# Two-layer transformer trunk with mixer, cross-attention, dense and expert feed-forward

A Trainium2 kernel in Tile, and a series of changes to it. Each change is traced through the code, then its result is given.

The kernel carries two 128-token tiles through a mixer, cross-attention and a feed-forward in each of two layers; the second feed-forward routes tokens to eight experts. Weights arrive as 8 KiB-per-partition chunks on the SP queue, and `half` splits each half chunk into a high part on ACT and a low part, mostly on DVE, so that PE can form three products per operand pair in PSUM banks. In `experts` a step projects gate and up weights for one place, then runs the down products of the step before, while `aside` hands out one small job after each `work`. Tags such as `raw`, `whi`, `w4` and `r8` are rings of a fixed number of slots, each slot going to a tile at its first write, in code order per tag. Blocks under `manual_schedule` keep ACT and DVE in code order, and the scheduler adds the semaphores.

## The inputs

The reference program's inputs, by name, type and shape:

~~~text
x: float32 [1, 256, 1024]
mem: float32 [1, 256, 1024]
norm_mem: float32 [1024]
norm_mix: float32 [2, 1024]
w_in: float32 [2, 1024, 3584]
pool_mix: float32 [2, 4, 128, 128]
pool_scale: float32 [2, 512]
sgu_ln_g: float32 [2, 512]
sgu_ln_b: float32 [2, 512]
w_spatial: float32 [2, 4, 128, 128]
b_spatial: float32 [2, 4, 128]
w_branch_a: float32 [2, 512, 1024]
w_branch_b: float32 [2, 512, 1024]
w_out: float32 [2, 1024, 1024]
norm_xattn: float32 [2, 1024]
w_xq: float32 [2, 1024, 1024]
w_xkv: float32 [2, 1024, 2048]
w_xo: float32 [2, 1024, 1024]
norm_ffn: float32 [2, 1024]
w_ff_gu: float32 [1, 1024, 5632]
w_ff_down: float32 [1, 2816, 1024]
w_router: float32 [1, 1024, 8]
w_moe_gu: float32 [1, 8, 1024, 7168]
w_moe_down: float32 [1, 8, 3584, 1024]
norm_final: float32 [1024]
~~~

## The kernel

This version passes the check below. Parts that the changes do not touch are left out, as marked.

~~~python
from contextlib import ExitStack
import numpy as np
import concourse.bass as bass
import concourse.tile as tile
from concourse import mybir
from concourse.bass import ds
from concourse._compat import with_exitstack
F32 = mybir.dt.float32
F32R = mybir.dt.float32r
I32 = mybir.dt.int32
U32 = mybir.dt.uint32
AF = mybir.ActivationFunctionType
ALU = mybir.AluOpType
AX = mybir.AxisListType
PSUM = bass.MemoryType.PSUM
D = 1024
T = 256
NT = 2
KB = 8
DEPTH = 2
HEADS = 4
D_FF = 2816
NE = 8
D_FE = 3584
EPS = 1e-6
WINDOWS = (2, 4, 8, 16)
BIG = 4096.0
NJ = D_FF // 256
EJ = D_FE // 512
EC = 6 * EJ
C_BAND = 0
C_FIRST = C_BAND + 512
C_OFF = C_FIRST + 512
C_END = C_OFF + 64
K_PART = 128
K_RANK = 129
K_LESS = 137
K_END = 145
S_WSP = 0
S_MIX = 512
S_END = 1024
S_LN = S_END
V_SCALE = 0
V_BSP = 4
V_END = 8
BACC = {"dynamic_dma_scratch_size": 1024}
LOOK_FIRST = 3
LOOK = 2
LOOK_PHASE = 2
SPARE = {15: "r8", 17: "w4"}
WEIGHT_BUFS = {"raw": 15, "whi": 4, "wlo": 4}
ACT_BUFS = {"w4": 2, "w2": 9, "r8": 4, "sel": 2}
SPLIT = ((0, 0), (0, 1), (1, 0))
RANK = (-1, 4, 0, 1, 5, 2, 6, 3)
NARROW = (1, 4, 6)
FEW = 4
LAST = ((0, 0, (0, 1)), (0, 1, (0, 1)), (1, 0, (0, 1)), (1, 1, (0,)), (1, 1, (1,)))
def nothing():
    pass
class Trunk:
    def __init__(self, ctx, tc, a, out):
        self.tc, self.nc, self.a, self.out = tc, tc.nc, a, out
        ep = ctx.enter_context
        self.cp = ep(tc.tile_pool(name="const", bufs=1))
        self.wp = Slots(ep(tc.tile_pool(name="weights", bufs=1)), WEIGHT_BUFS)
        self.ap = Slots(ep(tc.tile_pool(name="act", bufs=1)), ACT_BUFS)
        self.sp = ep(tc.tile_pool(name="small", bufs=4))
        self.pp = ep(tc.tile_pool(name="psum", bufs=8, space=PSUM))
        self.cst = self.cp.tile([128, K_END], F32, name="cst")
        self.x = [self.cp.tile([128, D], F32, name=f"x{t}") for t in range(NT)]
        self.pending = []
        self.fetched = None
        self.nhalf = self.cp.tile([128, NT], F32, name="nhalf")
        head = self.cp.tile([128, 128 + KB], F32, name="head")
        self.head, self.ident, self.mem_g = head, head[:, :128], head[:, 128:]
        self.scl = self.cp.tile([128, DEPTH * V_END], F32, name="scl")
        mem_r = self.cp.tile([128, NT], F32, name="mem_r")
        self.mem_r = [mem_r[:, t:t + 1] for t in range(NT)]
    def bank(self):
        return self.pp.tile([128, 512], F32, name="bank", tag="bank")
    def small(self, n, dt=F32):
        return self.sp.tile([128, n], dt, name=f"small{n}", tag=f"small{n}{dt}")
    def fetch(self, src, tag="raw"):
        if tag == "w4":
            raw = [self.ap.tile([128, 1024], F32, name="raw", tag=tag) for _ in range(2)]
            for h in range(2):
                self.fetched = self.nc.sync.dma_start(raw[h], src[:, h * 1024:(h + 1) * 1024])
            return raw
        raw = (self.wp if tag == "raw" else self.ap).tile([128, 2048], F32, name="raw", tag=tag)
        self.fetched = self.nc.sync.dma_start(raw, src)
        return [raw[:, :1024], raw[:, 1024:]]
    def half(self, r, pool=False):
        hi = self.wp.tile([128, 2, 512], F32R, name="whi")
        lo = self.wp.tile([128, 2, 512], F32R, name="wlo")
        h2 = hi.rearrange("p a b -> p (a b)")
        i = self.nc.scalar.activation(h2, r, AF.Copy)
        engine = self.nc.gpsimd if pool else self.nc.vector
        j = engine.tensor_tensor(lo.rearrange("p a b -> p (a b)"), r, h2.bitcast(F32), op=ALU.subtract)
        self.halved = i, j
        return hi, lo
    def weights(self, src):
        raw = self.fetch(src)
        return [self.half(raw[0]), self.half(raw[1])]
    def products(self, terms, first, last, late=None):
        mm = self.nc.tensor.matmul
        seen = set()
        for ps, a, w in terms:
            for v in a:
                mm(ps, v, w[0], start=first and id(ps) not in seen, stop=False)
                seen.add(id(ps))
        def low():
            left = [id(ps) for ps, _, _ in terms]
            for ps, a, w in terms:
                left.remove(id(ps))
                mm(ps, a[0], w[1], start=False, stop=last and id(ps) not in left)
        if late is None:
            low()
        else:
            for f in late:
                f()
            late[:] = [low]
    def split(self, hi, lo, src, engine=None):
        self.nc.scalar.activation(hi, src, AF.Copy)
        (engine or self.nc.vector).tensor_tensor(lo, src, hi.bitcast(F32), op=ALU.subtract)
    def accumulate(self, ps, lhs, halves, k0=0, first=True, last=True):
        for j, (hi, lo) in enumerate(halves):
            self.products([(ps, lhs(k0 + 2 * j + i), (hi[:, i], lo[:, i])) for i in range(2)],
                          first and j == 0, last and j == len(halves) - 1)
            if j == min(1, len(halves) - 1):
                self.flush()
        return ps
    def block(self, lhs, w, i, nchunk, ahead=None):
        stream = ahead or Stream(self, [w[c] for c in range(i * nchunk, (i + 1) * nchunk)])
        def one(t):
            return self.accumulate(self.bank(), lhs[t], stream.take(2 * nchunk))
        return [lambda: one(0), lambda: one(1)]
    def rstd(self, ms, r=None, n=1):
        v = self.small(n)
        self.nc.gpsimd.tensor_scalar_add(v, ms, EPS)
        r = self.small(n) if r is None else r
        self.nc.gpsimd.tensor_tensor(r, v, self.nhalf[:, :n], op=ALU.pow)
        return r
    def gain(self, row, g=None):
        g = self.wp.tile([128, 2048], F32, name="gain", tag="raw")[:, :D] if g is None else g
        with self.tc.issue_after(self.fetched.ins) if self.fetched else ExitStack():
            self.nc.sync.dma_start(g, bass.AP(tensor=row.tensor, offset=row.offset, ap=[[0, 128], [1, D]]))
        return g
    def rms(self, pool, x, g):
        nc = self.nc
        hn = pool.tile([128, D], F32, name="hn", tag="w4")
        ms = self.small(1)
        nc.scalar.activation(hn, x, AF.Square, scale=1.0 / 32.0, accum_out=ms)
        r = self.rstd(ms)
        nc.vector.scalar_tensor_tensor(hn, x, r, g, op0=ALU.mult, op1=ALU.mult)
        return hn
    def new_t(self, pool, tag="r8"):
        v = pool.tile([128, 2, KB, 128], F32R, name="tsplit", tag=tag)
        return v[:, 0], v[:, 1]
    def transpose_half(self, src, q, dst, scale=None):
# ... lines 160 to 167 left out
        else:
            self.nc.scalar.activation(h, ps, AF.Copy, scale=scale)
            self.nc.vector.scalar_tensor_tensor(l, ps, scale, h.bitcast(F32), op0=ALU.mult, op1=ALU.subtract)
    def transposed(self, pool, src, tag="r8"):
        dst = self.new_t(pool, tag)
        for q in range(2):
            self.transpose_half(src, q, dst)
        return self.by_block(*dst)
    @staticmethod
    def by_block(hi, lo):
        return lambda k: (hi[:, k], lo[:, k])
    @staticmethod
    def by_cols(hi, lo, t):
        return lambda k: (hi[:, k, t * 128:(t + 1) * 128], lo[:, k, t * 128:(t + 1) * 128])
    def residual(self, ps, t, n):
        xs = self.x[t][:, n * 512:(n + 1) * 512]
        self.nc.vector.tensor_tensor(xs, xs, ps, op=ALU.add)
    def mixer_params(self, l):
        nc, a, P = self.nc, self.a, self.ap
        prm = self.wp.tile([128, 2048], F32, name="prm", tag="raw")
# ... lines 188 to 191 left out
        wsp = P.tile([128, 4, 128], F32, name="wsp", tag="w2")
# ... lines 193 to 196 left out
    def mixer(self, l, h, m, ahead):
        nc, a, P = self.nc, self.a, self.ap
        w = a["w_in"][l]
        def act(ps, func, name, scale=1.0):
            s = P.tile([128, 512], F32, name=name, tag="w2")
            nc.scalar.activation(s, ps, func, scale=scale)
            return s
# ... lines 204 to 208 left out
        c = self.wp.tile([128, 2048], F32, name="bands", tag="raw")
# ... lines 210 to 226 left out
        asp = P.tile([128, 2, 4, T], F32R, name="asp", tag="r8")
# ... lines 228 to 272 left out
        ssp = P.tile([128, 2, 4, T], F32R, name="ssp", tag="r8")
# ... lines 274 to 283 left out
        def turn(t, q):
            if q == 0:
                mt.append(self.new_t(P))
            self.transpose_half(m[t], q, mt[t], 0.5)
# ... lines 288 to 317 left out
    def to_fp32_transposed(self, ps, dst, scale):
        s = self.ap.tile([128, 512], F32, name="td", tag="w2")
        self.nc.scalar.activation(s, ps, AF.Copy, scale=scale)
        def turn():
            pt = self.bank()
            for i in range(4):
                self.nc.tensor.transpose(pt[:, i * 128:(i + 1) * 128], s[:, i * 128:(i + 1) * 128], self.ident)
            self.split(*dst, pt.rearrange("p (a b) -> p a b", a=4))
        self.pending.append(turn)
    def flush(self):
        todo, self.pending = self.pending, []
        for f in todo:
            f()
    def keys(self, l, n, ahead=None, first=None):
        def one(t, f, then):
            ps = f() if first is None or t else first
            then()
            if (n, t) == (0, 0):
                self.kt = [self.wp.tile([128, KB, 256], F32R, name="kt", tag="raw") for _ in range(2)]
            self.to_fp32_transposed(ps, [k[:, 4 * n:4 * n + 4, t * 128:(t + 1) * 128] for k in self.kt], self.mem_r[t])
        fs = self.block(self.mem_t, self.a["w_xkv"][l], n, 2, ahead)
        return [lambda then=nothing: one(0, fs[0], then), lambda then=nothing: one(1, fs[1], then)]
    def values(self, l, n):
        def one(t, f, then):
            ps = f()
            then()
            if (n, t) == (0, 0):
                self.v = [self.wp.tile([128, NT, D], F32R, name="v", tag="raw") for _ in range(2)]
            hi, lo = [v[:, t, n * 512:(n + 1) * 512] for v in self.v]
            self.nc.scalar.activation(hi, ps, AF.Copy, scale=self.mem_r[t])
            self.nc.vector.scalar_tensor_tensor(lo, ps, self.mem_r[t], hi.bitcast(F32), op0=ALU.mult, op1=ALU.subtract)
        fs = self.block(self.mem_t, self.a["w_xkv"][l], 2 + n, 2)
        return [lambda then=nothing: one(0, fs[0], then), lambda then=nothing: one(1, fs[1], then)]
    def attend(self, q, hp, prs):
        nc, P = self.nc, self.ap
        s = P.tile([128, 512], F32, name="td", tag="w2")
# ... lines 354 to 358 left out
        qt = [P.tile([128, 4, 128], F32R, name="qt", tag="w2") for _ in range(2)]
# ... lines 360 to 372 left out
        pr = P.tile([128, 512], F32, name="pr", tag="w2")
# ... lines 374 to 384 left out
    def mix_values(self, hp, prs, ot):
        nc, P = self.nc, self.ap
        prt = []
        for i in range(2):
# ... lines 389 to 393 left out
            prt.append([P.tile([128, 2, T], F32R, name="prt", tag="w2") for _ in range(2)])
# ... lines 395 to 407 left out
    def attention(self, l, h, fill, ahead, rest=False):
        a, P = self.a, self.ap
        fill = list(fill)
        ot, ch, prs = [], {}, [[], []]
        def start(hp, t, f):
            ps = f()
            ch[hp, t] = self.attend(ps, hp, prs[hp])
            next(ch[hp, t])
        def step(*which):
            for c in which:
                next(ch[c])
        def filler():
            if fill:
                fill.pop(0)()
        q0 = self.block(h, a["w_xq"][l], 0, 2, ahead)
        q1 = self.block(h, a["w_xq"][l], 1, 2)
        out = self.out_proj(lambda t: self.by_cols(*ot, t), a["w_xo"][l])
        start(0, 0, q0[0])
        start(0, 1, q0[1])
        step((0, 0))
        start(1, 0, q1[0])
        step((0, 0), (0, 1))
        start(1, 1, q1[1])
        step((0, 1), (1, 0))
        ot += [P.tile([128, KB, T], F32R, name="ot", tag="r8") for _ in range(2)]
        mix = [self.mix_values(hp, prs[hp], ot) for hp in range(2)]
        filler()
        next(mix[0])
        step((1, 0), (1, 1))
        filler()
        while len(fill) > 1:
            filler()
        next(mix[0])
        step((1, 1))
        filler()
        out(0, 0)
        next(mix[1])
        out(1, 0)
        next(mix[1])
        if not rest:
            for n in range(2):
                out(0, 1, (n,))
                out(1, 1, (n,))
            return
        out(0, 1)
        return lambda *which: out(1, 1, *which)
    def gate(self, pool, g, u, n):
        s = pool.tile([128, n * 128], F32, name="sg", tag="w2")
        self.nc.scalar.activation(s, g, AF.Silu)
        self.nc.vector.tensor_tensor(s, s, u, op=ALU.mult)
        return s
    def turn(self, pool, s, n):
        ps = self.bank()
        for i in range(n):
            self.nc.tensor.transpose(ps[:, i * 128:(i + 1) * 128], s[:, i * 128:(i + 1) * 128], self.ident)
        hi = pool.tile([128, n, 128], F32R, name="hghi", tag="w2")
        lo = pool.tile([128, n, 128], F32R, name="hglo", tag="w2")
        self.split(hi.rearrange("p a b -> p (a b)"), lo.rearrange("p a b -> p (a b)"), ps[:, :n * 128])
        return hi, lo
    def dense_ffn(self, l, h, ahead):
        a, P = self.a, self.ap
        y = [[self.bank() for _ in range(2)] for _ in range(NT)]
        def down(j, hg):
            halves = self.weights(a["w_ff_down"][l // 2][j])
            for t in range(NT):
# ... lines 473 to 490 left out
    def moe(self, l, last):
# ... lines 492 to 495 left out
        wg = P.tile([128, KB * NE + KB], F32, name="wr", tag="w2")
        wr, gc = wg[:, :KB * NE].rearrange("p (k e) -> p k e", e=NE), wg[:, KB * NE:]
        nc.sync.dma_start(wr, a["w_router"][li].rearrange("p (k e) -> p k e", e=NE))
        nc.sync.dma_start(gc, a["norm_ffn_c"][l])
        nc.vector.tensor_tensor(wr, wr, gc[:, :, None].to_broadcast([128, KB, NE]), op=ALU.mult)
        tri = P.tile([128, 2, 128], F32R, name="tri", tag="w2")
        tri, ones = tri[:, 0], tri[:, 1]
        nc.vector.tensor_scalar(tri, iota, self.cst[:, K_PART:K_PART + 1], None, op0=ALU.is_gt)
        nc.vector.tensor_scalar(ones, iota, 0.0, None, op0=ALU.is_ge)
        xs = [P.tile([128, D], F32, name="xs", tag="w4") for _ in range(NT)]
        g = self.gain(a["norm_ffn"][l], xs[1])
        htd = [P.tile([128, 2, D], F32R, name="htd", tag="r8") for _ in range(NT)]
        rs = P.tile([128, NT], F32, name="rs")
        rs = [rs[:, t:t + 1] for t in range(NT)]
        ms = [self.small(1) for _ in range(NT)]
        route = P.tile([128, NT, 4 * NE], F32, name="route", tag="w2")
        mx = [route[:, t, :NE] for t in range(NT)]
        ix = [P.tile([128, NE], U32, name=f"ix{t}") for t in range(NT)]
        fx = [route[:, t, NE:NE + 2] for t in range(NT)]
        oh = [route[:, t, 2 * NE:].rearrange("p (a e) -> p a e", a=2) for t in range(NT)]
        mask = [P.tile([128, NE], F32R, name=f"mask{t}") for t in range(NT)]
        table, placed = [P.tile([128, 6, NE], F32, name=n) for n in ("table", "placed")]
        pos, comb = [table[:, t] for t in range(NT)], [table[:, NT + t] for t in range(NT)]
        count = P.tile([128, 1 + NE], I32, name="count")
        base = table[:, 2 * NT + 1]
        shift = P.tile([128, 128], F32R, name="shift")
        nc.vector.tensor_scalar(shift, iota, self.cst[:, K_PART:K_PART + 1], -64.0, op0=ALU.subtract, op1=ALU.is_equal)
        hts = P.tile([128, NT, KB, 128], F32, name="ht", tag="r8")
        def scaled(t, n):
            cs = slice(n * 512, (n + 1) * 512)
            nc.vector.tensor_tensor(xs[t][:, cs], self.x[t][:, cs], g[:, cs], op=ALU.mult)
        def factor(t):
            nc.scalar.activation(htd[t][:, 0], self.x[t], AF.Square, scale=1.0 / 32.0, accum_out=ms[t])
            self.rstd(ms[t], rs[t])
        def high(t):
            nc.scalar.activation(htd[t][:, 0], xs[t], AF.Copy, scale=rs[t])
        def low(t, cs=slice(0, D)):
            nc.vector.scalar_tensor_tensor(htd[t][:, 1, cs], xs[t][:, cs], rs[t], htd[t][:, 0, cs].bitcast(F32),
                                           op0=ALU.mult, op1=ALU.subtract)
        def flip(t, q, scalar):
# ... lines 536 to 540 left out
            if scalar:
                nc.scalar.activation(hq, ps, AF.Copy)
            else:
                nc.vector.tensor_copy(hq, ps)
        def logits(t, ps, q):
            for k in range(4 * q, 4 * q + 4):
                nc.tensor.matmul(ps[:, :8 * NE], hts[:, t, k], wr[:, k, None, :].to_broadcast([128, 8, NE]),
                                 start=k == 0, stop=k == KB - 1)
        def top(t, ps):
            nc.vector.max(mx[t], ps[:, :NE])
# ... lines 551 to 556 left out
        def place(t, ps):
            nc.vector.tensor_tensor(pos[t], pos[t], ps[:, :NE], op=ALU.add)
        def choose(pcol, places=(0,)):
            s = P.tile([128, len(places), 128], F32R, name="sel")
            for i, p in enumerate(places):
                if p in NARROW:
                    nc.vector.tensor_scalar(s[:, i].rearrange("p (a b) -> p a b", a=2),
                                            iota[:, None, :64].to_broadcast([128, 2, 64]), pcol[:, i:i + 1], None,
                                            op0=ALU.is_equal)
                else:
                    nc.vector.tensor_scalar(s[:, i], iota, pcol[:, i:i + 1], None, op0=ALU.is_equal)
            return s
        def spans(places):
            if places[0] in NARROW:
                return [slice(0, 64), slice(64, 192)], slice(64, 256)
            ends = [128 * i + (64 if p in NARROW else 128) for i, p in enumerate(places)]
            return [slice(128 * i, e) for i, e in enumerate(ends)], slice(0, ends[-1])
        def collect(ps, ks, t, v, sel, places=(0,)):
            w = 512 // len(ks)
            cols = spans(places)[1]
            moving = sel.rearrange("p n s -> p (n s)")[:, cols]
            for i, k in enumerate(ks):
                nc.tensor.matmul(ps[:, i * w:i * w + cols.stop - cols.start], htd[t][:, v, k * 128:(k + 1) * 128],
                                 moving, start=t == 0 and i == 0, stop=t == NT - 1 and i == len(ks) - 1)
        def gathered(ps, ks, v, xg, places=(0,)):
            p = ps.rearrange("p (k c) -> p k c", k=len(ks))
            for x, cols in zip(xg, spans(places)[0]):
                dst = x[v][:, ks[0]:ks[-1] + 1] if len(x) == 2 else x[0][:, ks[0]:ks[-1] + 1, 64 * v:64 * v + 64]
                if v == 0:
                    nc.scalar.activation(dst, p[:, :, cols], AF.Copy)
                else:
                    nc.vector.tensor_copy(dst, p[:, :, cols])
        def slot_tiles(places):
            res = []
            for p in places:
                if p in NARROW:
                    res.append([P.tile([128, KB, 128], F32R, name="xg", tag="w4")])
                else:
                    x = P.tile([128, 2, KB, 128], F32R, name="xg", tag="r8")
                    res.append([x[:, v] for v in range(2)])
            return res
        def slots(sel, n):
            ps = self.bank()
            for e in range(n):
                for t in range(NT):
                    o = (NT * e + t) * 128
                    nc.tensor.transpose(ps[:, o:o + 128], sel[t][:, e].bitcast(F32), self.ident)
            st = P.tile([128, n, T], F32R, name="selt", tag="w2")
            nc.vector.tensor_copy(st, ps[:, :n * T].rearrange("p (n t) -> p n t", n=n))
            return [st[:, e] for e in range(n)]
        def prepare(places, res):
            p0 = places[0]
            sel = [choose(placed[:, t, p0:p0 + len(places)], places) for t in range(NT)]
            yield
            yield
            xg = slot_tiles(places)
            yield from gather(sel, xg, places)
            res += zip(xg, [[st] for st in slots(sel, len(places))])
        def gather(sel, xg, places=(0,)):
            n = len(xg)
            for k in range(0, KB, 4 // n):
                ks = list(range(k, k + 4 // n))
                for v in range(2):
                    ps = self.bank()
                    for t in range(NT):
                        collect(ps, ks, t, v, sel[t], places)
                    gathered(ps, ks, v, xg, places)
                    yield
        def up(src, j, xg):
            g = self.accumulate(self.bank(), xg, self.weights(src(6 * j)) + self.weights(src(6 * j + 1)))
            u = self.accumulate(self.bank(), xg, self.weights(src(6 * j + 2)) + self.weights(src(6 * j + 3)))
            return self.gate(P, g, u, 4)
        def down(src, j, hg, y):
            halves = self.weights(src(6 * j + 4)) + self.weights(src(6 * j + 5))
            for i, (hi, lo) in enumerate(halves):
                self.products([(y[n], (hg[0][:, i], hg[1][:, i]), (hi[:, n], lo[:, n])) for n in range(2)],
                              j == 0 and i == 0, j == EJ - 1 and i == 3)
        def scatter(y, st, ccol, n, whole=False):
            ys = []
            if whole:
                st = st.bitcast(F32)
            def parts():
                for _ in range(1 if whole else 2):
                    ys.append(P.tile([128, 512], F32 if whole else F32R, name="ysplit", tag="w2"))
                if whole:
                    nc.scalar.activation(ys[0], y[n], AF.Copy)
                else:
                    self.split(ys[0], ys[1], y[n])
            def add(t):
                ps = self.bank()
                for v in range(len(ys)):
                    nc.tensor.matmul(ps, st[:, t * 128:(t + 1) * 128], ys[v], start=v == 0, stop=v == len(ys) - 1)
                x = self.x[t][:, n * 512:(n + 1) * 512]
                nc.vector.scalar_tensor_tensor(x, ps, ccol[t], x, op0=ALU.mult, op1=ALU.add)
            return [parts] + [lambda t=t: add(t) for t in range(NT)]
        def scatter_all(y, st, ccol):
            fs = [scatter(y, st, ccol, n) for n in range(2)]
            for i in range(1 + NT):
                for f in fs:
                    f[i]()
        def down_last(srcs, hg, late, y, st, ccol):
            srcs = [s.rearrange("p (i n c) -> p i n c", i=2, n=2) for s in srcs]
            raws = [self.wp.tile([128, 4, 512], F32, name="raw", tag="raw") for _ in range(2)]
            for n, c, i in LAST:
                nc.sync.dma_start(raws[n][:, 2 * c + i[0]:2 * c + i[-1] + 1], srcs[c][:, i[0]:i[-1] + 1, n])
            w = [[], []]
            def part(n, m, engine=None):
                k = len(w[n])
                hi, lo = [self.wp.tile([128, m, 512], F32R, name=v) for v in ("whi", "wlo")]
                self.split(hi, lo, raws[n][:, k:k + m], engine)
                w[n] += [(hi[:, i], lo[:, i]) for i in range(m)]
            def mul(n, *ks):
                self.products([(y[n], (hg[0][:, k], hg[1][:, k]), w[n][k]) for k in ks], False, ks[-1] == 3, late)
            fs = [scatter(y, st[0], ccol, n, n == 1) for n in range(2)]
            part(0, 2)
            part(0, 2)
            mul(0, 0, 1)
            part(1, 2)
            mul(0, 2, 3)
            part(1, 1, nc.gpsimd)
            part(1, 1)
            mul(1, 0, 1)
            fs[0][0]()
            mul(1, 2)
            mul(1, 3)
            late[0]()
            fs[0][1]()
            fs[1][0]()
            fs[0][2]()
            self.finish_squares(0)
            for f in fs[1][1:]:
                f()
            self.finish_squares(1)
            self.finish_rows()
        def gates():
# ... lines 692 to 712 left out
            more = P.tile([128, m, m], F32, name="more", tag="w2")
# ... lines 714 to 717 left out
            at = P.tile([128, m, m], F32, name="at", tag="w2")
# ... lines 719 to 721 left out
            each = P.tile([128, 6, m, m], F32, name="each", tag="w2")
            nc.vector.tensor_tensor(each, at[:, None].to_broadcast([128, 6, m, m]),
                                    table[:, :, None, 1:].to_broadcast([128, 6, m, m]), op=ALU.mult)
            nc.vector.tensor_reduce(placed[:, :, 1:], each, axis=AX.X, op=ALU.add)
            nc.vector.tensor_copy(placed[:, :, 0], table[:, :, 0])
            yield
            nc.vector.tensor_scalar(base[:, 1:], rank, float(FEW), -64.0, op0=ALU.is_ge, op1=ALU.mult)
            nc.vector.memset(base[:, :1], 0.0)
            used, most = self.small(NE), self.small(1)
            nc.vector.tensor_tensor(used, placed[:, 2 * NT], self.cst[:, K_LESS:K_LESS + NE], op=ALU.add)
            nc.vector.tensor_reduce(most, used, axis=AX.X, op=ALU.max)
            nc.vector.tensor_copy(count[:, :1], most)
            nc.vector.tensor_copy(count[:, 1:], placed[:, 2 * NT + 1])
        steps = [(p, j) for p in range(NE) for j in range(EJ)]
        order = []
        for i, (p, j) in enumerate(steps):
            order += [(p, 6 * j + c) for c in range(4)]
            if i:
                p, j = steps[i - 1]
                order += [(p, 6 * j + c) for c in (4, 5)]
        first = []
        def chunk(p, c):
            if p == 0:
                return w_moe[c]
            if not first:
                first.extend(nc.values_load(count[0:1, 1 + q:2 + q], engines=[mybir.EngineType.SP], min_val=0,
                                            max_val=(NE - 1) * EC) for q in range(1, NE))
            return w_moe[ds(first[p - 1] + c, 1)].rearrange("a p c -> p (a c)")
        with tc.manual_schedule(engines={mybir.EngineType.DVE, mybir.EngineType.Activation}):
            feed = Stream(self, [lambda o=o: chunk(*o) for o in order], LOOK_FIRST, spare=SPARE, tail=True)
            scaled(0, 0)
            scaled(0, 1)
            factor(0)
            last((0,))
            flip(0, 0, True)
            flip(0, 1, False)
# ... lines 758 to 760 left out
            feed.take(2, True)
            last((1,), (0,))
            lg = [self.bank() for _ in range(NT)]
            logits(0, lg[0], 0)
            logits(0, lg[0], 1)
            top(0, lg[0])
            last((1,), (1,))
            flip(1, 0, True)
            pp = [self.bank() for _ in range(NT)]
# ... lines 770 to 772 left out
            flip(1, 1, True)
            sel = [choose(pos[0][:, 0:1])]
            scaled(1, 1)
            low(0)
# ... lines 777 to 780 left out
            for k, v, ps in bank[:3]:
                collect(ps, range(k, k + 4), 0, v, sel[0])
            top(1, lg[1])
            feed.take(3, True)
            nc.tensor.matmul(pp[1][:, :NE], tri, mask[1], start=False, stop=True)
            for k, v, ps in bank[3:]:
                collect(ps, range(k, k + 4), 0, v, sel[0])
            place(1, pp[1])
            sel.append(choose(pos[1][:, 0:1]))
            high(1)
            xg = slot_tiles((0,))
            low(1, slice(0, 512))
            for k, v, ps in bank[:3]:
                collect(ps, range(k, k + 4), 1, v, sel[1])
            for k, v, ps in bank[:2]:
                gathered(ps, range(k, k + 4), v, xg)
            low(1, slice(512, D))
            for k, v, ps in bank[2:]:
                if k:
                    collect(ps, range(k, k + 4), 1, v, sel[1])
                gathered(ps, range(k, k + 4), v, xg)
            gate = gates()
# ... lines 803 to 809 left out
        with tc.If(n > 128):
            for _ in self.finish_start():
                pass
            with tc.For_i(0, NE, 1) as e:
                src = lambda i: w_moe[ds(e * EC + i, 1)].rearrange("a p c -> p (a c)")
                for more in range(2):
                    pc, cc = [], []
                    for t in range(NT):
# ... lines 818 to 823 left out
                        nc.vector.tensor_copy(c1, comb[t][:, ds(e, 1)])
                        pc.append(p1)
                        cc.append(c1)
                    sel = [choose(p) for p in pc]
                    st = slots(sel, 1)[0]
                    xg = slot_tiles((0,))
                    for _ in gather(sel, xg):
                        pass
                    xg = self.by_block(*xg[0])
                    y = [self.bank() for _ in range(2)]
                    for j in range(EJ):
                        down(src, j, self.turn(P, up(src, j, xg), 4), y)
                    scatter_all(y, st, cc)
# ... lines 837 to 839 left out
    def experts(self, feed, steps, xg, st, prepare, scatter, gate, placed, shift, down_last, end):
        P, nc = self.ap, self.nc
        nxt = [(xg, [])]
        nxt_st = nxt[0][1]
        aside = [lambda: nxt_st.extend(st())]
        late = []
        def work(terms, first, last, late=None):
            hi, lo = feed.next()
            self.products([t(hi, lo) for t in terms], first, last, late)
            if aside:
                f = aside[0]
                if callable(f):
                    aside.pop(0)()
                elif next(f, self) is self:
                    aside.pop(0)
        def project(ps, x, then=nothing):
            for i in range(4):
                work([lambda hi, lo, k=k: (ps, [v[:, 2 * i + k] for v in x], (hi[:, k], lo[:, k])) for k in range(2)],
                     i == 0, i == 3)
                if i == 1:
                    then()
            return ps
        def down(j, hg, y, part, late=None):
            for i in part:
                work([lambda hi, lo, n=n: (y[n], [v[:, i] for v in hg], (hi[:, n], lo[:, n])) for n in range(2)],
                     j == 0 and i == 0, j == EJ - 1 and i == 3, late)
        def folding(ps):
            low = P.tile([128, 512], F32R, name="fold", tag="w2")
            nc.scalar.activation(low, ps, AF.Copy)
            return lambda: nc.tensor.matmul(ps, shift, low, start=False, stop=True, skip_group_check=True)
        def wide(s, hg):
            hg += self.turn(P, s, 4)
        def narrow(s, hg):
            ps = self.bank()
            for i in range(4):
                nc.tensor.transpose(ps[:, i * 128:(i + 1) * 128], s[:, i * 128:(i + 1) * 128], self.ident)
            both = P.tile([128, 4, 128], F32R, name="hg", tag="w2")
            p = ps.rearrange("p (a b) -> p a b", a=4)
            self.split(both[:, :, :64], both[:, :, 64:], p[:, :, :64])
            hg.append(both)
        last = None
        for e, j in steps:
            few = e in NARROW
            if j == 0:
                cur = nxt.pop(0)
                feed.look = LOOK if e else LOOK_FIRST
            x = cur[0]
            s = P.tile([128, 512], F32, name="sg", tag="w2")
            hg = []
            g = project(self.bank(), x)
            if few:
                fold = folding(g)
                def folded(g=g, s=s, fold=fold):
                    fold()
                    nc.scalar.activation(s, g, AF.Silu)
                u = project(self.bank(), x, folded)
                fold = folding(u)
            else:
                nc.scalar.activation(s, g, AF.Silu)
                u = project(self.bank(), x)
                nc.vector.tensor_tensor(s, s, u, op=ALU.mult)
            if last:
                down(*last, range(0, 2))
                if few:
                    fold()
                    nc.vector.tensor_tensor(s, s, u, op=ALU.mult)
                else:
                    wide(s, hg)
                down(*last, range(2, 4), late if (e, j) == (NE - 1, EJ - 1) else None)
                if few:
                    narrow(s, hg)
            else:
                aside += [nothing] * 2 + [lambda s=s, hg=hg: wide(s, hg)]
            if j == 0:
                if last:
                    aside += self.scattering(scatter, *ends)
                y = [self.bank() for _ in range(2)]
                ends = y, cur[1], [placed[:, NT + t, e:e + 1] for t in range(NT)]
            if (e, j) == (0, 1):
                aside.append(gate)
            if j == (2 if e else 4) and e % 2 == 0 and e + 1 < NE:
                aside.append(prepare(range(e + 1, min(e + 3, NE)), nxt))
            if (e, j) == (NE - 1, 2):
                aside.append(self.finish_start())
            last = j, hg, y
        down_last(end(), hg, late, *ends)
    def scattering(self, scatter, y, st, ccol):
        fs = [scatter(y, st[0], ccol, n) for n in range(2)]
        res = [fs[0][0], fs[1][0]]
        for f in fs[0][1:] + fs[1][1:]:
            res += [f, nothing, nothing]
        return res
    def finish_start(self):
        nc, P = self.nc, self.ap
        self.g = P.tile([128, D], F32, name="gain", tag="w4")
        row = P.tile([1, D], F32, name="row", tag="w4")
        nc.sync.dma_start(row, self.a["norm_final"].rearrange("(a d) -> a d", a=1))
        ones = P.tile([1, 128], F32R, name="ones", tag="sel")
        nc.vector.tensor_scalar(ones, self.cst[0:1, :128], 0.0, None, op0=ALU.is_ge)
        xg = P.tile([128, NT, D], F32, name="xg", tag="r8")
        self.xg = [xg[:, t] for t in range(NT)]
        self.ms = [self.small(NT) for _ in range(2)]
        yield
        for n in range(2):
            cs = slice(n * 512, (n + 1) * 512)
            hi, lo = [P.tile([1, 512], F32R, name="grow", tag="w2") for _ in range(2)]
            self.split(hi, lo, row[:, cs], nc.gpsimd)
            yield
            yield
            ps = self.bank()
            nc.tensor.matmul(ps, ones, hi, start=True, stop=False)
            nc.tensor.matmul(ps, ones, lo, start=False, stop=True)
            nc.scalar.activation(self.g[:, cs], ps, AF.Copy)
            yield
    def finish_squares(self, n):
        nc = self.nc
        cs = slice(n * 512, (n + 1) * 512)
        for t in range(NT):
            sq = self.ap.tile([128, 512], F32, name="sq", tag="w2")
            nc.scalar.activation(sq, self.x[t][:, cs], AF.Square, scale=1.0 / 32.0, accum_out=self.ms[n][:, t:t + 1])
            if n == 0:
                nc.gpsimd.tensor_tensor(self.xg[t][:, cs], self.x[t][:, cs], self.g[:, cs], op=ALU.mult)
# ... lines 962 to 975 left out
    def run(self):
        self.nc.vector.memset(self.nhalf, -0.5)
        self.layers()
    def load(self):
        nc, a, P = self.nc, self.a, self.ap
        nc.sync.dma_start(self.head, a["head"])
        mem = P.tile([128, NT, D], F32, name="mem", tag="r8")
        mg = P.tile([128, NT, D], F32, name="mg", tag="r8")
        ms = [mem[:, t] for t in range(NT)]
        nc.sync.dma_start(ms[0], a["mem"][:128])
        raw = self.wp.tile([128, 2048], F32, name="raw", tag="raw")
        raw = [[raw[:, :1024], raw[:, 1024:]]]
        for h in range(2):
            nc.sync.dma_start(raw[0][h], a["w_xkv"][0][0][:, h * 1024:(h + 1) * 1024])
        nc.sync.dma_start(ms[1], a["mem"][128:])
        raw.append(self.fetch(a["w_xkv"][0][1]))
        dst = [self.new_t(self.wp, "raw") for _ in range(NT)]
        self.mem_t = [self.by_block(*d) for d in dst]
        def factor(t):
            v = self.small(1)
            nc.scalar.activation(mg[:, t], ms[t], AF.Square, scale=1.0 / 32.0, accum_out=v)
            self.rstd(v, self.mem_r[t])
# ... lines 998 to 1007 left out
        with self.tc.manual_schedule(engines={mybir.EngineType.DVE, mybir.EngineType.Activation}):
            factor(0)
            fs = [turn(0, 0), turn(0, 1)]
            fs[0]()
            halves = [self.half(raw[0][0])]
            fs[1]()
            halves.append(self.half(raw[0][1]))
            ps = self.accumulate(self.bank(), self.mem_t[0], halves, 0, True, False)
            factor(1)
            halves.append(self.half(raw[1][0]))
            halves.append(self.half(raw[1][1]))
            fs = [turn(1, 0), turn(1, 1)]
            fs[0]()
# ... lines 1021 to 1025 left out
    def normed(self, row, fill, ahead=None):
        g = self.gain(row)
        hn = [self.rms(self.ap, x, g) for x in self.x]
        res = []
        with ExitStack() as order:
            def split_ahead():
                ahead.take(LOOK_PHASE)
                for i in self.halved:
                    order.enter_context(self.tc.issue_after(i.ins))
            for t in range(NT):
                if t < len(fill):
                    fill[t](split_ahead if t == len(fill) - 1 and ahead else nothing)
                res.append(self.transposed(self.ap, hn[t]))
        return res, hn
    def layers(self):
        nc, a = self.nc, self.a
# ... lines 1042 to 1046 left out
        def ahead(w):
            return Stream(self, [w[0], w[1]])
# ... lines 1049 to 1051 left out
        s = ahead(a["w_xq"][0])
        h, _ = self.normed(a["norm_xattn"][0], k[0, 1], s)
        self.attention(0, h, v[0, 0] + v[0, 1], s)
        s = ahead(a["w_ff_gu"][0])
        h, _ = self.normed(a["norm_ffn"][0], k[1, 0], s)
        self.dense_ffn(0, h, s)
        s = ahead(a["w_in"][1])
        h, m = self.normed(a["norm_mix"][1], k[1, 1], s)
        self.mixer(1, h, m, s)
        s = ahead(a["w_xq"][1])
        h, _ = self.normed(a["norm_xattn"][1], v[1, 0], s)
        self.moe(1, self.attention(1, h, v[1, 1], s, True))
class Stream:
    def __init__(self, trunk=None, chunks=(), look=0, got=(), spare={}, tail=False):
        self.trunk, self.got, self.raw = trunk, list(got), None
        self.look, self.tail, self.used = look, tail, 0
        self.todo = [(c, h, spare.get(i, "raw")) for i, c in enumerate(chunks) for h in range(2)]
    def take(self, n, pool=False):
        while len(self.got) < n:
            src, h, tag = self.todo.pop(0)
            if h == 0:
                self.raw = self.trunk.fetch(src() if callable(src) else src, tag)
            self.got.append(self.trunk.half(self.raw[h], pool or self.tail and not self.todo))
        return self.got[:n]
    def next(self):
        self.used += 1
        ahead = min(self.used + self.look, len(self.got) + len(self.todo))
        return self.take(ahead)[self.used - 1]
class Slots:
    def __init__(self, pool, bufs):
        self.pool, self.bufs = pool, bufs
    def tile(self, shape, dt, name=None, tag=None):
        return self.pool.tile(shape, dt, name=name, tag=tag or name, bufs=self.bufs.get(tag or name, 1))
@with_exitstack
def trunk_kernel(ctx: ExitStack, tc: tile.TileContext, a, out: bass.AP):
    Trunk(ctx, tc, a, out).run()
def _moving(w):
    k, n = w.shape
    return w.reshape(k // 512, 4, 128, n // 512, 512).transpose(3, 0, 2, 1, 4).reshape(-1, 128, 2048)
def _moving_k(w):
    k, n = w.shape
    return w.reshape(k // 512, 4, 128, n // 512, 512).transpose(0, 3, 2, 1, 4).reshape(-1, 128, 2048)
def _rows(w):
    return w.reshape(w.shape[0] // 256, 2, 128, D).transpose(0, 2, 1, 3).reshape(-1, 128, 2048)
# ... lines 1096 to 1107 left out
def _counts():
    i = np.arange(128, dtype=np.float32)
    less = [64.0 if p in NARROW else 0.0 for p in range(NE)]
    row = np.concatenate([i, [0.0], RANK, less]).astype(np.float32)
    c = np.tile(row, (128, 1))
    c[:, K_PART] = i
    return c
def _layout(i):
    i = {k: np.asarray(v) for k, v in i.items()}
    r = {"x": i["x"][0], "mem": i["mem"][0], "cst": _counts(), "bands": _bands(), "norm_final": i["norm_final"],
         "head": np.concatenate([np.eye(128, dtype=np.float32), i["norm_mem"].reshape(KB, 128).T], axis=1)}
    for n in ("norm_mix", "norm_xattn", "norm_ffn"):
        r[n] = i[n]
# ... lines 1121 to 1128 left out
    for gu, dn in zip(i["w_moe_gu"], i["w_moe_down"]):
        m = np.empty((NE, EJ, 6, 128, 2048), gu.dtype)
        for e in range(NE):
            m[e, :, 0:2] = _moving(gu[e][:, :D_FE]).reshape(EJ, 2, 128, 2048)
            m[e, :, 2:4] = _moving(gu[e][:, D_FE:]).reshape(EJ, 2, 128, 2048)
            m[e, :, 4:6] = _rows(dn[e]).reshape(EJ, 2, 128, 2048)
        moe.append(m.reshape(NE * EC, 128, 2048))
# ... lines 1136 to 1148 left out
def kernel(**inputs):
# ... lines 1150 to 1153 left out
    for name, arr in _layout(inputs).items():
        arrays[f"in_{name}"] = arr
        aps[name] = nc.dram_tensor(f"in_{name}", arr.shape, mybir.dt.from_np(arr.dtype), kind="ExternalInput").ap()
    out = nc.dram_tensor("out", (T, D), F32, kind="ExternalOutput").ap()
# ... lines 1158 to 1162 left out
~~~

## The check

Each version is built for the chip and then run in the instruction-level simulator with its race detector on. The run must end, and the outputs must be finite and agree with the reference within bounds. A version can fail by a data race (a PSUM bank conflict among them), a semaphore race, a deadlock, NaN or inf, wrong values, a read of memory that it has not written, or a refusal by the build. The simulator fills memory that was never written with NaN and refuses most reads of bytes that still belong to an earlier tile. Tile gives a tile its slot at its first write; tiles of one tag take their slots in the order in which the code first writes them, while other ready work may be reordered; a deadlock over slots is found when the kernel is built.

## Change 1, to the kernel above

~~~diff
--- before.py
+++ after.py
@@ -47,7 +47,7 @@
 LOOK_FIRST = 3
 LOOK = 2
 LOOK_PHASE = 2
-SPARE = {15: "r8", 17: "w4"}
+SPARE = {15: "r8"}
 WEIGHT_BUFS = {"raw": 15, "whi": 4, "wlo": 4}
 ACT_BUFS = {"w4": 2, "w2": 9, "r8": 4, "sel": 2}
 SPLIT = ((0, 0), (0, 1), (1, 0))
~~~

This change removes entry 17 from `SPARE`, so that chunk of the expert stream is fetched into a `raw` tile instead of two `w4` tiles. Two things are to be checked: whether the chunk's `raw` tile can obtain one of the 15 slots without waiting on work queued behind it, and whether the `w4` tiles `xs`, `xg`, `gain` and `row` obtain their two slots in order.

`order` puts 16 chunks in front of step (0, 3): four each for (0, 0), (0, 1) and (0, 2), and two each for the downs of (0, 0) and (0, 1). Chunk 17 is the second of (0, 3). With chunk 15 in `r8`, it is the seventeenth `raw` tile of the stream, so of 15 slots it needs two given back. Chunks 0 and 1 are read by four `half` calls, in `feed.take(1)`, `feed.take(2, True)`, `feed.take(3, True)` and `feed.take(4, True)`, all ahead of it. `LOOK_FIRST` = 3 keeps the current half and three more, four `whi` and `wlo` tiles in four slots. The wait points only at earlier work.

In `w4`, `xs` is last read by `low(1, slice(512, D))`, before `experts`. The `xg` of places 1, 4 and 6 are prepared after (0, 4), (2, 2) and (4, 2). Place 1 ends at (1, 6), before place 4 is written. Places 4 and 6 overlap only until (4, 6): two tiles, two slots. `row` and `gain` come after (7, 2), when (6, 6) has read place 6 for the last time.

Verdict: it passes the check.

Result: the version passed the check.

## Change 2, on top of change 1

~~~diff
--- before.py
+++ after.py
@@ -45,15 +45,18 @@
 V_END = 8
 BACC = {"dynamic_dma_scratch_size": 1024}
 LOOK_FIRST = 3
-LOOK = 2
+LOOK = 4
 LOOK_PHASE = 2
-SPARE = {15: "r8"}
-WEIGHT_BUFS = {"raw": 15, "whi": 4, "wlo": 4}
-ACT_BUFS = {"w4": 2, "w2": 9, "r8": 4, "sel": 2}
+SPARE = {12: "r8"}
+WEIGHT_BUFS = {"raw": 12, "whi": 3, "wlo": 3}
+ACT_BUFS = {"w4": 3, "w2": 11, "r8": 4, "sel": 2}
 SPLIT = ((0, 0), (0, 1), (1, 0))
-RANK = (-1, 4, 0, 1, 5, 2, 6, 3)
-NARROW = (1, 4, 6)
+RANK = (-1, 4, 3, 5, 2, 1, 6, 0)
+NARROW = (1, 3, 6)
 FEW = 4
+LAG = 3
+PACE = 3, 2
+AHEAD = {(0, 0): (1,), (0, 4): (2, 3), (2, 4): (4,), (4, 1): (5, 6), (5, 3): (7,)}
 LAST = ((0, 0, (0, 1)), (0, 1, (0, 1)), (1, 0, (0, 1)), (1, 1, (0,)), (1, 1, (1,)))
 def nothing():
     pass
~~~

This change raises `LOOK` to 4, resizes the weight and activation rings, moves `SPARE`, permutes `RANK`, alters `NARROW`, and adds three constants. Two things are to be checked: whether each `whi` and `wlo` tile split `LOOK` halves ahead finds one of three slots without waiting on work ordered after it, and whether the places whose `RANK` reaches `FEW` are exactly those in `NARROW`.

`LOOK` is read only where `experts` sets `feed.look`; `load` uses the same `whi` and `wlo` rings long before that. `RANK` holds 4, 5 and 6 at places 1, 3 and 6, which is `NARROW`, so the two tuples agree with `FEW` = 4. What decides is in `load`.

There `halves` collects four halves of `a["w_xkv"][0]`, chunks 0 and 1, under `manual_schedule`. `keys` uses `first` only for `t` == 0; for `t` == 1, `stream.take(2 * nchunk)` takes all four against `mem_t[1]`. That operand is filled by `turn(1, 0)` and `turn(1, 1)`, called after the fourth half.

Three halves hold the three `whi` slots, each owed a product with `mem_t[1]`. The fourth half's `i = self.nc.scalar.activation(h2, r, AF.Copy)` waits for a slot and stops ACT; its subtraction needs that result and stops DVE. The Trainium skill "PSUM — Partial Sum Buffer" states that neither GpSimd nor DMA reaches PSUM, so the transposes can leave only through ACT or DVE. `mem_t[1]` is never filled, the products never run, and no slot returns.

Verdict: it deadlocks.

Result: the version deadlocked.

~~~text
DeadlockException: Deadlock detected!
Tile whi_143 (needed by I-145, InstActivation from kernel.py::99) is waiting for a slot of tag 'whi' (without tag= or offset=, a tile's tag is its name) of pool 'weights' (bufs=3); all of that tag's slots are held by whi_111, whi_117, whi_139.
If the tiles on a line above must be live at the same time, raise bufs= for their tag or give some of them another tag.
  line 1161, in kernel: with tile.TileContext(nc) as tc:
~~~

## Change 3, to the kernel above

This one passes the check and is taken as given; a later change starts from it.

~~~diff
--- before.py
+++ after.py
@@ -567,7 +567,7 @@
                     nc.vector.tensor_scalar(s[:, i], iota, pcol[:, i:i + 1], None, op0=ALU.is_equal)
             return s
         def spans(places):
-            if places[0] in NARROW:
+            if places[0] in NARROW and len(places) > 1:
                 return [slice(0, 64), slice(64, 192)], slice(64, 256)
             ends = [128 * i + (64 if p in NARROW else 128) for i, p in enumerate(places)]
             return [slice(128 * i, e) for i, e in enumerate(ends)], slice(0, ends[-1])
~~~

## Change 4, on top of change 3

~~~diff
--- before.py
+++ after.py
@@ -47,13 +47,15 @@
 LOOK_FIRST = 3
 LOOK = 2
 LOOK_PHASE = 2
-SPARE = {15: "r8", 17: "w4"}
-WEIGHT_BUFS = {"raw": 15, "whi": 4, "wlo": 4}
-ACT_BUFS = {"w4": 2, "w2": 9, "r8": 4, "sel": 2}
+SPARE = {14: "r8"}
+WEIGHT_BUFS = {"raw": 14, "whi": 4, "wlo": 4}
+ACT_BUFS = {"w4": 3, "w2": 11, "r8": 4, "sel": 2}
 SPLIT = ((0, 0), (0, 1), (1, 0))
-RANK = (-1, 4, 0, 1, 5, 2, 6, 3)
-NARROW = (1, 4, 6)
+RANK = (-1, 4, 0, 5, 1, 6, 2, 3)
+NARROW = (1, 3, 5)
 FEW = 4
+LAG = 3
+AHEAD = {(0, 0): (1,), (0, 4): (2, 3), (2, 3): (4, 5), (4, 3): (6, 7)}
 LAST = ((0, 0, (0, 1)), (0, 1, (0, 1)), (1, 0, (0, 1)), (1, 1, (0,)), (1, 1, (1,)))
 def nothing():
     pass
@@ -591,6 +593,8 @@
             for p in places:
                 if p in NARROW:
                     res.append([P.tile([128, KB, 128], F32R, name="xg", tag="w4")])
+                elif p == NE - 1:
+                    res.append([P.tile([128, KB, 128], F32R, name="xg", tag="w4") for _ in range(2)])
                 else:
                     x = P.tile([128, 2, KB, 128], F32R, name="xg", tag="r8")
                     res.append([x[:, v] for v in range(2)])
@@ -732,7 +736,7 @@
             nc.vector.tensor_reduce(most, used, axis=AX.X, op=ALU.max)
             nc.vector.tensor_copy(count[:, :1], most)
             nc.vector.tensor_copy(count[:, 1:], placed[:, 2 * NT + 1])
-        steps = [(p, j) for p in range(NE) for j in range(EJ)]
+        steps = braided()
         order = []
         for i, (p, j) in enumerate(steps):
             order += [(p, 6 * j + c) for c in range(4)]
@@ -877,13 +881,14 @@
             p = ps.rearrange("p (a b) -> p a b", a=4)
             self.split(both[:, :, :64], both[:, :, 64:], p[:, :, :64])
             hg.append(both)
-        last = None
+        last, held, done = None, {}, None
         for e, j in steps:
             few = e in NARROW
             if j == 0:
-                cur = nxt.pop(0)
+                x, back = nxt.pop(0)
+                held[e] = x, [], (back, [placed[:, NT + t, e:e + 1] for t in range(NT)])
                 feed.look = LOOK if e else LOOK_FIRST
-            x = cur[0]
+            x, y, ends = held[e]
             s = P.tile([128, 512], F32, name="sg", tag="w2")
             hg = []
             g = project(self.bank(), x)
@@ -910,19 +915,19 @@
                     narrow(s, hg)
             else:
                 aside += [nothing] * 2 + [lambda s=s, hg=hg: wide(s, hg)]
+            if done:
+                aside += self.scattering(scatter, *done)
+            done = (y, *ends) if j == EJ - 1 else None
             if j == 0:
-                if last:
-                    aside += self.scattering(scatter, *ends)
-                y = [self.bank() for _ in range(2)]
-                ends = y, cur[1], [placed[:, NT + t, e:e + 1] for t in range(NT)]
-            if (e, j) == (0, 1):
+                y += [self.bank() for _ in range(2)]
+            if (e, j) == (0, 0):
                 aside.append(gate)
-            if j == (2 if e else 4) and e % 2 == 0 and e + 1 < NE:
-                aside.append(prepare(range(e + 1, min(e + 3, NE)), nxt))
+            if (e, j) in AHEAD:
+                aside.append(prepare(AHEAD[e, j], nxt))
             if (e, j) == (NE - 1, 2):
                 aside.append(self.finish_start())
             last = j, hg, y
-        down_last(end(), hg, late, *ends)
+        down_last(end(), hg, late, *done)
     def scattering(self, scatter, y, st, ccol):
         fs = [scatter(y, st[0], ccol, n) for n in range(2)]
         res = [fs[0][0], fs[1][0]]
@@ -1061,6 +1066,12 @@
         s = ahead(a["w_xq"][1])
         h, _ = self.normed(a["norm_xattn"][1], v[1, 0], s)
         self.moe(1, self.attention(1, h, v[1, 1], s, True))
+def braided():
+    a, b, rest = [[(p, j) for p in ps for j in range(EJ)] for ps in ((0, 2, 4), (1, 3, 5), (6, 7))]
+    res = a[:LAG]
+    for i in range(len(b)):
+        res += [b[i]] + a[i + LAG:i + LAG + 1]
+    return res + rest
 class Stream:
     def __init__(self, trunk=None, chunks=(), look=0, got=(), spare={}, tail=False):
         self.trunk, self.got, self.raw = trunk, list(got), None
~~~

This change interleaves the expert steps through `braided`, schedules `prepare` from `AHEAD`, resizes the rings, and puts the last place's `xg` in two `w4` tiles. Two things are to be checked: whether `gates` has written `count` and `placed` before `chunk` and `prepare` first use them, and whether `gain` and `row` in `finish_start` obtain `w4` slots without waiting on work ordered behind them.

After (0, 0) `aside` receives two `nothing`, `wide`, `gate` and then `prepare((1,), nxt)`. The list is worked through from the front, so `prepare` reads `placed` only once `gates` has ended. Place 1's first chunk starts at half 33, taken by the thirtieth `work`, by which time `gates` has ended. What decides is `w4`.

Place 7's `xg` holds two of the three slots and is read by every `project` up to (7, 6). `scattering`'s fourteen entries from (7, 0) are used up in (7, 2), so `finish_start` runs from the first `work` of (7, 3). Its first call writes `row` by DMA: the third slot. Its fourth call reaches `nc.scalar.activation(self.g[:, cs], ps, AF.Copy)`, the first write of `gain`, which needs a fourth.

ACT, in code order, stops there. The up projection of (7, 3) and all later ones need halves whose ACT copy stands behind it, so `xg` stays live. `row` still owes its `n` == 1 `split`, also on ACT behind it. No holder can let go, and the build finds a deadlock.

Verdict: it deadlocks.

Result: the version deadlocked.

~~~text
DeadlockException: Deadlock detected!
Tile gain_13232 (needed by I-13279, InstActivation from kernel.py::957) is waiting for a slot of tag 'w4' of pool 'act' (bufs=3); all of that tag's slots are held by row_13233, xg_10447, xg_10448.
Tile raw_13627 (needed by I-13628, InstDMACopy from kernel.py::92) is waiting for a slot of tag 'raw' (without tag= or offset=, a tile's tag is its name) of pool 'weights' (bufs=14); all of that tag's slots are held by raw_13282, raw_13308, raw_13335, raw_13366, raw_13390, raw_13412, raw_13436, raw_13458, raw_13481, raw_13512, raw_13536, raw_13558, raw_13582, raw_13604.
If the tiles on a line above must be live at the same time, raise bufs= for their tag or give some of them another tag.
  line 1169, in kernel: with tile.TileContext(nc) as tc:
~~~

## Change 5, to the kernel above

~~~diff
--- before.py
+++ after.py
@@ -51,9 +51,11 @@
 WEIGHT_BUFS = {"raw": 15, "whi": 4, "wlo": 4}
 ACT_BUFS = {"w4": 2, "w2": 9, "r8": 4, "sel": 2}
 SPLIT = ((0, 0), (0, 1), (1, 0))
-RANK = (-1, 4, 0, 1, 5, 2, 6, 3)
-NARROW = (1, 4, 6)
+RANK = (-1, 4, 0, 5, 1, 6, 2, 3)
+NARROW = (1, 3, 5)
 FEW = 4
+LAG = 3
+AHEAD = {(0, 0): (1,), (0, 4): (2, 3), (2, 3): (4, 5), (4, 3): (6, 7)}
 LAST = ((0, 0, (0, 1)), (0, 1, (0, 1)), (1, 0, (0, 1)), (1, 1, (0,)), (1, 1, (1,)))
 def nothing():
     pass
~~~

This change permutes `RANK`, moves the narrow places to 1, 3 and 5, and adds the constants `LAG` and `AHEAD`. Two things are to be checked: whether the places whose `RANK` is at least `FEW` are exactly those in `NARROW`, and whether the `xg` tiles of each prepared pair fit the `w4` and `r8` slots beside `htd` and the place being computed.

`RANK` is now (-1, 4, 0, 5, 1, 6, 2, 3). Its entries of at least `FEW` = 4 are the 4, 5 and 6 at places 1, 3 and 5, and `NARROW` is (1, 3, 5). `_counts` builds its rank and `less` rows from the same tuples, so device and host agree. The pairs (1, 2), (3, 4) and (5, 6) all begin narrow: `spans` moves columns 64:256, one copy of the narrow place and the wide one, 192 columns in a `w` of 256.

Each pair needs one `w4` tile and one `r8` tile. In `r8` the four slots hold the two `htd`, the wide place being read and the wide place being gathered: 0 with 2, 2 with 4, 4 with 6, then 6 with 7. Chunk 15's tile is split during (0, 2), before (0, 4) asks for place 2. In `w4`, chunk 17 is split by the start of (0, 3); then places 1, 3 and 5 follow, each read out at its step 6 before the next is prepared. `row` and `gain` find both slots free after (7, 2). `LAG` and `AHEAD` are read nowhere.

Verdict: it passes the check.

Result: the version passed the check.

## Change 6, to the kernel above

~~~diff
--- before.py
+++ after.py
@@ -591,6 +591,8 @@
             for p in places:
                 if p in NARROW:
                     res.append([P.tile([128, KB, 128], F32R, name="xg", tag="w4")])
+                elif p == NE - 1:
+                    res.append([P.tile([128, KB, 128], F32R, name="xg", tag="w4") for _ in range(2)])
                 else:
                     x = P.tile([128, 2, KB, 128], F32R, name="xg", tag="r8")
                     res.append([x[:, v] for v in range(2)])
~~~

This change gives the last place's `xg` two `w4` tiles instead of one `r8` tile. Two things are to be checked: whether both tiles obtain `w4` slots while the `xg` of place 6 is still being read, and whether `gain` and `row` in `finish_start` obtain `w4` slots without waiting on work ordered behind them.

Place 6 is in `NARROW`, so its `xg` is one `w4` tile, read by every `project` up to (6, 6). `prepare` for place 7 is appended at (6, 2), when `scattering`'s fourteen entries from (6, 0) are spent, so it starts with the first `work` of (6, 3). Its third call writes place 7's first tile on ACT, the second of two slots. Its fourth reaches `nc.vector.tensor_copy(dst, p[:, :, cols])`, the first write of the second tile, and no slot is left.

`manual_schedule` holds DVE to code order, so DVE stops at that copy. The fourth `feed.next()` has split only `LOOK` = 2 halves beyond the current one. The `wlo` subtraction of every later half of place 6 stands behind the copy, so the up projection of (6, 3) cannot finish, nor (6, 4) to (6, 6) run. Place 6's tile stays live and the copy waits on it: deadlock.

`finish_start` holds a second fault: after (7, 2) `row` and `gain` want two slots while place 7 would hold both until (7, 6). The copy in (6, 3) comes first.

Verdict: it deadlocks.

Result: the version deadlocked.

~~~text
DeadlockException: Deadlock detected!
Tile xg_12240 (needed by I-12268, InstTensorCopy from kernel.py::588) is waiting for a slot of tag 'w4' of pool 'act' (bufs=2); all of that tag's slots are held by xg_10208, xg_12239.
Tile raw_12611 (needed by I-12612, InstDMACopy from kernel.py::90) is waiting for a slot of tag 'raw' (without tag= or offset=, a tile's tag is its name) of pool 'weights' (bufs=15); all of that tag's slots are held by raw_12272, raw_12312, raw_12337, raw_12357, raw_12385, raw_12403, raw_12424, raw_12444, raw_12464, raw_12484, raw_12512, raw_12530, raw_12551, raw_12571, raw_12591.
If the tiles on a line above must be live at the same time, raise bufs= for their tag or give some of them another tag.
  line 1160, in kernel: with tile.TileContext(nc) as tc:
~~~

## Change 7, on top of change 5

~~~diff
--- before.py
+++ after.py
@@ -47,9 +47,9 @@
 LOOK_FIRST = 3
 LOOK = 2
 LOOK_PHASE = 2
-SPARE = {15: "r8", 17: "w4"}
-WEIGHT_BUFS = {"raw": 15, "whi": 4, "wlo": 4}
-ACT_BUFS = {"w4": 2, "w2": 9, "r8": 4, "sel": 2}
+SPARE = {14: "r8"}
+WEIGHT_BUFS = {"raw": 14, "whi": 4, "wlo": 4}
+ACT_BUFS = {"w4": 3, "w2": 11, "r8": 4, "sel": 2}
 SPLIT = ((0, 0), (0, 1), (1, 0))
 RANK = (-1, 4, 0, 5, 1, 6, 2, 3)
 NARROW = (1, 3, 5)
~~~

This change takes one slot from `raw`, adds one to `w4` and two to `w2`, and reduces `SPARE` to chunk 14 in `r8`. Two things are to be checked: whether 14 `raw` slots serve every phase's long-lived tiles and weight chunks without a cycle of waits, and whether chunk 14 obtains an `r8` slot in first-write order beside `htd`, `hts` and `xg`.

A `raw` slot is 8 KiB per partition, a `w4` slot 4 KiB and a `w2` slot 2 KiB, so one `raw` pays exactly for one `w4` and two `w2`. The `raw` tiles that outlive a chunk are two each for `mem_t`, `kt` and `v`, and `prm`, `bands` and `gain`: nine. Even both layers' `prm` and `bands` together make eleven of 14. In `take` and `weights` a chunk's only readers are its two `half` calls, both issued before the next chunk is fetched, so its slot returns through work ahead of any later chunk.

Sixteen chunks precede (0, 3), so chunk 14 is the first down chunk of (0, 1). Its first half is half 29, taken at the twenty-sixth `work`, in (0, 2). In `r8`, `htd`, `hts` and place 0's `xg` are written before it. `hts` is read only by `logits`, which must precede `top(1, lg[1])`, itself ahead of that `xg`. Two `htd` and one `xg` then leave the fourth slot for chunk 14. Its second half is split at the next `work`, long before `prepare` after (0, 4) writes place 2 into `r8`. No wait points forward.

Verdict: it passes the check.

Result: the version passed the check.
